# A change to a kernel

A Trainium2 kernel in raw Bass. Each change is traced through the code before it is run; then its result is given, and at the end why.

## The inputs

From the reference program:

~~~python
D_MODEL = 2048
BATCH = 1
SEQ = 256
DEPTH = 2
CHUNK = 64
N_META = 16
N_MIXERS = 2
N_S5_LAYERS = (DEPTH + 1) // 2
N_ATT_LAYERS = DEPTH // 2
EPS = 1e-6
S5_WIDTH = D_MODEL // 2
S5_GROUP = 16
S5_GROUPS = S5_WIDTH // S5_GROUP
S5_STATE = 64
DT_MIN = 1e-3
DT_MAX = 1e-1
HEAD_DIM = 64
N_HEADS = D_MODEL // HEAD_DIM
N_KV = N_HEADS // 8
GQA = N_HEADS // N_KV
Q_WIDTH = N_HEADS * HEAD_DIM
KV_WIDTH = N_KV * HEAD_DIM
WINDOW = 128
WINDOW_CHUNKS = WINDOW // CHUNK
REL_BUCKETS = 32
REL_MAX_DIST = 128
D_FF = 4 * D_MODEL
kernel_name = "hybrid_s5_swa_sink_streaming_trunk"
~~~

The reference program's inputs, by name, type and shape:

~~~text
x: float32 [1, 256, 2048]
meta_tokens: float32 [16, 2048]
norm_mix_gain: float32 [2, 2048]
norm_mlp_gain: float32 [2, 2048]
s5_w_in: float32 [1, 2048, 1024]
s5_log_dt: float32 [1, 64]
s5_a_re: float32 [1, 64, 64]
s5_a_im: float32 [1, 64, 64]
s5_b_re: float32 [1, 64, 64, 16]
s5_b_im: float32 [1, 64, 64, 16]
s5_c_re: float32 [1, 64, 16, 64]
s5_c_im: float32 [1, 64, 16, 64]
s5_d: float32 [1, 1024]
s5_w_glu: float32 [1, 1024, 1024]
s5_b_glu: float32 [1, 1024]
s5_w_out: float32 [1, 1024, 2048]
attn_w_qkv: float32 [1, 2048, 2560]
attn_q_gain: float32 [1, 64]
attn_k_gain: float32 [1, 64]
attn_sinks: float32 [1, 32]
attn_w_o: float32 [1, 2048, 2048]
rel_bias_table: float32 [32, 32]
mlp_w1: float32 [2, 2048, 8192]
mlp_w2: float32 [2, 8192, 2048]
~~~

## The kernel

This version passes the check below. Parts that the changes do not touch are left out, as marked.

~~~python
import math
from contextlib import ExitStack
import numpy as np
import concourse.bass as bass
from concourse import mybir
F32, F32R, I32 = mybir.dt.float32, mybir.dt.float32r, mybir.dt.int32
ACT, ALU, AX = mybir.ActivationFunctionType, mybir.AluOpType, mybir.AxisListType
D, NMETA, SEQ = 2048, 16, 256
L = NMETA + SEQ
KT = D // 128
DFF = 4 * D
EPS = 1e-6
WIDTH, GROUPS, GCH, STATE = D // 2, 64, 16, 64
CT = WIDTH // 128
PAIRS = GROUPS // 2
CHUNKS = L // 2
HD, NH, NKV = 64, 32, 4
CHUNK, NC = 64, SEQ // 64
# ... lines 19 to 21 left out
QKVW = D + 2 * NKV * HD
H_IN, H_GLU, H_OUT, H_MLP0 = 0, 16, 24, 40
H_QKV = H_MLP0 + 256
H_WO = H_QKV + 40
H_MLP1 = H_WO + 32
H_END = H_MLP1 + 256
G_IN, G_GLU, G_OUT, G_MLP0 = 0, 2, 4, 8
# ... lines 29 to 34 stand in the diff
REL0 = L - 1
NREL = REL0 + CHUNK
NEG = -1.0e30
# ... lines 38 to 55 left out
def trunk(nc, x, meta, g_mix, g_mlp, w_in, log_dt, a_re, a_im, b_re, b_im, c_re, c_im, d_skip,
# ... lines 57 to 60 left out
    def sem(name):
        if name not in sems:
            sems[name] = ctx.enter_context(nc.semaphore(name))
        return sems[name]
# ... lines 65 to 73 left out
    with ctx:
# ... lines 75 to 79 left out
        vecs = sb("vecs", [128, NVEC])
# ... lines 81 to 85 left out
        acc = ctx.enter_context(nc.psum_tensor("acc", [128, 8, 512], F32))
        ident, ones, block64 = cst[:, 0, :], cst[:, 1, :], cst[:, 2, :]
# ... lines 88 to 94 left out
        rbuf = at(AR, "rbuf", [128, 4, L])
        asq = at(AR + 4352, "asq", [128, 4, L])
        sqb = at(AR + 8704, "sqb", [128, 4, L])
        ssq = at(AR + 13056, "ssq", [128, 4, L])
# ... lines 99 to 102 left out
        vrow = at(AR + 75776 + 4096, "vrow", [NVEC, 128])
# ... lines 104 to 107 left out
        biast = at(A0 + 1536, "biast", [NH, NREL])
# ... lines 109 to 127 left out
        yb = at(AR + 33792 + 13056, "yb", [128, 2, L])
        tb = at(AR + 33792 + 15232, "tb", [128, L])
        ghb = at(AR + 50176 + 4352, "ghb", [128, 2, L])
        thb = at(AR + 50176 + 6528, "thb", [128, L])
        g_hi = at(HG + 17408, "g_hi", [128, CT, L], F32R)
        g_lo = at(HG + 26112, "g_lo", [128, CT, L], F32R)
# ... lines 134 to 155 left out
        o_hi = at(HG, "o_hi", [128, KT, SEQ], F32R)
        o_lo = at(HG + 17408, "o_lo", [128, KT, SEQ], F32R)
# ... lines 158 to 166 left out
        def load_half(sp, h0, i, src):
            if h0 >= RING:
                sp.wait_ge(sem("lo_split"), half(h0 - RING + 1, i))
            sp.dma_start(raw[:, h0 % RING, :, :], src).then_inc(s_raw[h0 % RING], 16)
# ... lines 171 to 182 left out
        def mm_half(pe, h0, i, bset, xh, xl, kt, cols, first, last, packed=False):
            pe.wait_ge(sem("lo_split"), half(h0 + 1, i))
            k, n_tok = h0 % RING, cols.stop - cols.start
            for n in range(4):
                for t in range(2):
                    for j, (w, xx) in enumerate(((whi, xh), (whi, xl), (wlo, xh))):
                        o = acc[:, bset + n // 2, SEQ * (n % 2):SEQ * (n % 2 + 1)] if packed \
                            else acc[:, 4 * bset + n, 0:n_tok]
                        m = nc.tensor.matmul(o, w[:, k, t, 128 * n:128 * n + 128], xx[:, kt + t, cols],
                                             start=first and t == 0 and j == 0 and not (packed and n % 2),
                                             stop=last and t == 1 and j == 2, skip_group_check=packed)
            m.then_inc(sem("half_used"), 1)
        ALLT, REAL = slice(0, L), slice(NMETA, L)
        def mm_group(pe, h0, i, g0, gi, xh, xl, halves, cols, ready=None):
            if g0 >= 2:
                pe.wait_ge(sem("group_out"), g0 - 1 if gi is None else g0 - 1 + 6 * gi)
            for j in range(halves):
                if ready:
                    ready(j)
                mm_half(pe, h0 + j, i, g0 % 2, xh, xl, 2 * j, cols, j == 0, j == halves - 1)
        def norm_act(act, k, g, cols, written):
            act.wait_ge(*written)
            for t in range(4 * g, 4 * g + 4):
                last = nc.scalar.activation(gained[k][0][:, t, cols], h[:, t, cols], ACT.Copy,
                                            scale=vecs[:, V_GAIN + 16 * k + t:V_GAIN + 16 * k + t + 1])
            last.then_inc(sem("hg_hi_ready"), 1)
            if 4 * k + g > 0:
                act.wait_ge(sem("ssq_ready"), 4 * k + g)
            nc.scalar.activation(sqb[:, :, cols], h[:, 4 * g:4 * g + 4, cols],
                                 ACT.Square).then_inc(sem("sq_ready"), 1)
        def norm_dve(dve, k, g, cols):
            dve.wait_ge(sem("hg_hi_ready"), 4 * k + g + 1)
            for t in range(4 * g, 4 * g + 4):
                last = nc.vector.scalar_tensor_tensor(
                    out=gained[k][1][:, t, cols], in0=h[:, t, cols],
# ... lines 218 to 223 stand in the diff
        def norm_pe(pe, k, bank, cols):
            n = cols.stop - cols.start
            for g in range(4):
                pe.wait_ge(sem("ssq_ready"), 4 * k + g + 1)
                m = nc.tensor.matmul(acc[:, bank, 0:n], ones, ssq[:, g, cols], start=g == 0, stop=g == 3)
            m.then_inc(sem("stat_ready"), 1)
        chain = [0]
        def link(ins):
            chain[0] += 1
            ins.then_inc(sem("dve_chain"), 1)
            nc.vector.wait_ge(sem("dve_chain"), chain[0])
# ... lines 235 to 238 left out
        def norm_rstd_dve(dve, k, cols):
            n = cols.stop - cols.start
            bank = STAT_BANK[k]
            dve.wait_ge(sem("stat_ready"), k + 1)
            nc.vector.tensor_scalar(var[:, cols], acc[:, bank, 0:n], 1.0 / D, EPS, ALU.mult,
                                    ALU.add).then_inc(sem("var_ready"), 1)
            dve.wait_ge(sem("rs0_ready"), k + 1)
            link(nc.vector.tensor_copy(rstd[:, cols], rs0[:, cols]))
            newton(rstd[:, cols], var[:, cols], rs0[:, cols])
        def norm_rstd_act(act, k, cols):
# ... lines 249 to 251 left out
            nc.scalar.activation(rs0[:, cols], rs0[:, cols], ACT.Exp, scale=-0.5).then_inc(sem("rs0_ready"), 1)
        STAT_BANK = [7, 4 * ((G_MLP0 + 1) % 2), 4 * ((G_QKV + 1) % 2), 4 * ((G_MLP1 + 1) % 2)]
        def mlp_pe(pe, H, G, layer, c, i, cols):
# ... lines 255 to 259 left out
            for g in range(2):
                def ready(j):
                    if i is None and c == 0 and g == 0 and j % 2 == 0:
                        pe.wait_ge(sem("hg_ready"), 4 * k + j // 2 + 1)
                    if i is None and c == 0 and g == 0 and j == 6:
                        pe.wait_ge(sem("group_out"), g0)
                        norm_pe(pe, k, STAT_BANK[k], cols)
# ... lines 267 to 269 left out
            for g in range(4):
                def ready(j):
                    if g == 0 and j % 2 == 0:
                        pe.wait_ge(sem("a_ready"), c_val(16 * layer + j // 2 + 1, 2))
                mm_group(pe, h0 + 16 + 4 * g, i, g0 + 2 + g, i, a_hi, a_lo, 4, atok, ready)
        def mlp_dve(dve, H, G, layer, c, i, cols, last_chunk):
# ... lines 276 to 284 left out
            for j in range(32):
                ends = {7: 0, 15: 1, 19: 2, 23: 3, 27: 4, 31: 5}.get(j)
                if ends is not None:
# ... lines 288 to 290 left out
                    src = acc[:, 4 * ((g0 + ends) % 2):4 * ((g0 + ends) % 2) + 4, 0:n]
# ... lines 292 to 297 left out
                            op0=ALU.max, op1=ALU.mult).then_inc(sem("group_out"), 1)
                    else:
                        g = ends - 2
                        dve.wait_ge(sem("group_out"), g0 + ends - 5 if i is None else g0 + ends - 5 + 6 * i)
                        dst = h[:, 4 * g:4 * g + 4, cols]
                        nc.vector.tensor_tensor(dst, dst, src, ALU.add).then_inc(sem("group_out"), 1)
# ... lines 304 to 309 left out
        def mlp_act(act, H, G, layer, c, i, cols, last_chunk):
            h0, g0 = (H + 32 * c, G + 6 * c) if i is None else (H, G)
            n = cols.stop - cols.start
            for j in range(32):
# ... lines 314 to 318 left out
                if ends in (0, 1):
                    cnt = 16 * layer + ends + (2 * c if i is None else 2 * i)
                    act.wait_ge(sem("group_out"), g0 + ends + 1 if i is None else g0 + ends + 1 + 6 * i)
                    if layer or c or ends or i is not None:
                        act.wait_ge(sem("a_ready"), cnt)
                    nc.scalar.activation(asq[:, :, 0:n], rbuf[:, :, 0:n], ACT.Square).then_inc(sem("a_sq_ready"), 1)
# ... lines 325 to 327 left out
                if last_chunk and ends is not None and ends >= 2 and layer == 0:
                    norm_act(act, 2, ends - 2, ALLT, (sem("group_out"), g0 + ends + 1))
# ... lines 330 to 334 left out
        def scale_c(eng, tt, lnk, power, re, im, done):
# ... lines 336 to 343 left out
            lnk(tt(o, o, t, ALU.add))
# ... lines 345 to 348 left out
        @block.sync
        def _(sp):
# ... lines 351 to 356 stand in the diff
                        src = w[256 * j:256 * j + 256, col0 + 512 * g:col0 + 512 * g + 512]
                        load_half(sp, h0 + halves * g + j, None, src.rearrange("(t p) n -> p t n", p=128))
            def stream_mlp(H, layer):
                with sp.Fori(0, 8) as c:
                    for g in range(2):
                        for j in range(8):
                            src = w1[layer, 256 * j:256 * j + 256, bass.ds(c * 1024 + 512 * g, 512)]
                            load_half(sp, H + 8 * g + j, c, src.rearrange("(t p) n -> p t n", p=128))
                    for g in range(4):
                        for j in range(4):
                            src = w2[layer, bass.ds(c * 1024 + 256 * j, 256), 512 * g:512 * g + 512]
                            load_half(sp, H + 16 + 4 * g + j, c, src.rearrange("(t p) n -> p t n", p=128))
            stream(H_IN, w_in[0], 2, 8)
            stream(H_GLU, w_glu[0], 2, 4)
            stream(H_OUT, w_out[0], 4, 4)
# ... lines 372 to 378 stand in the diff
                    sp.wait_ge(sem("ob_act" if tb == 0 else "ob_dve"), g + 1)
                    sp.dma_start(out[0, 128 * tb:128 * tb + 128, 512 * g:512 * g + 512],
                                 ob[:, 2 * g + tb, :]).then_inc(sem("out_landed"), 16)
            sp.wait_ge(sem("out_landed"), 8 * 16)
        @block.tensor
        def _(pe):
            tr = nc.tensor.transpose
            pe.wait_ge(sem("bias_in_landed"), 32)
# ... lines 387 to 397 stand in the diff
                for t in range(4):
                    k, bank = 4 * b + t, 4 * (b % 2) + t
                    tr(acc[:, bank, 0:NMETA], ms[:, 128 * k:128 * k + 128], ident[0:NMETA, 0:NMETA])
                    for tb in range(2):
                        m = tr(acc[:, bank, NMETA + 128 * tb:NMETA + 128 * tb + 128],
                               xs[:, tb, 128 * k:128 * k + 128], ident)
                m.then_inc(sem("x_tr"), 1)
            pe.wait_ge(sem("x_out"), 4)
# ... lines 406 to 437 left out
                    pe.wait_ge(sem("group_out"), k // 2 + 1)
# ... lines 439 to 450 left out
            def s5_in(i):
# ... lines 452 to 454 left out
                else:
                    pe.wait_ge(sem("v_read"), i)
# ... lines 457 to 464 left out
            def s5_out(i):
# ... lines 466 to 468 left out
                if i >= 2:
                    pe.wait_ge(sem("y_read"), i - 1)
# ... lines 471 to 476 left out
                for r in range(2):
                    for part in range(2):
                        for a in range(4):
                            m = nc.tensor.matmul(
                                acc[32 * a:32 * a + 32, bank, CHUNKS * r + 1:CHUNKS * (r + 1)],
# ... lines 482 to 502 stand in the diff
                        pe.wait_ge(sem("z_ready"), j // 2 + 1)
                mm_group(pe, H_OUT + 4 * g, None, G_OUT + g, None, a_hi, a_lo, 4, ALLT, ready)
            mlp_pe(pe, H_MLP0, G_MLP0, 0, 0, None, ALLT)
            with pe.Fori(1, 7) as c:
                mlp_pe(pe, H_MLP0, G_MLP0, 0, None, c, ALLT)
            mlp_pe(pe, H_MLP0, G_MLP0, 0, 7, None, ALLT)
            def kv_stats():
                pe.wait_ge(sem("group_out"), G_QKV + 1)
# ... lines 511 to 534 left out
                    pe.wait_ge(sem("s_read"), s)
# ... lines 536 to 546 left out
            def turn_probs(s):
                pe.wait_ge(sem("p_ready"), s + 1)
                if s % 2 == 0:
                    pe.wait_ge(sem("s_read"), s + 2)
# ... lines 551 to 554 left out
                tr(acc[:, 6, 128:256], pnm[:, :, :].rearrange("p a b -> p (a b)"),
                   ident).then_inc(sem("t_ready"), 1)
            def values(s):
# ... lines 558 to 561 left out
                for par in range(2):
                    rows = slice(64 * par, 64 * par + 64)
# ... lines 564 to 567 left out
                                         start=cp == 0, stop=False, skip_group_check=True)
                    for t in range(4):
                        m = nc.tensor.matmul(acc[rows, 7, 128 * t:128 * t + 128], vm[:, n, 2 * t + par, :],
# ... lines 571 to 577 stand in the diff
                if j == 2:
                    scores(2 * n + 1)
                if j == 3:
# ... lines 581 to 589 stand in the diff
                    pe.wait_ge(sem("var_ready"), 3)
                if g >= 3:
                    values(2 * (g - 3) + 1)
                if g >= 1:
                    pe.wait_ge(sem("group_out"), G_QKV + g)
                if g == 2:
                    pe.wait_ge(sem("kv_read"), 1)
                def ready(j):
                    if g == 0 and j % 2 == 0:
                        pe.wait_ge(sem("hg_ready"), 8 + j // 2 + 1)
                    if g == 0 and j == 6:
                        pe.wait_ge(sem("group_out"), G_QKV)
                        norm_pe(pe, 2, STAT_BANK[2], ALLT)
                    if g == 1 and j == 1:
                        kv_stats()
                if g == 0:
                    mm_group(pe, H_QKV, None, G_QKV, None, hg_hi, hg_lo, 8, ALLT, ready)
                    continue
                for j in range(8):
                    ready(j)
                    mm_half(pe, H_QKV + 8 * g + j, None, 0, hg_hi, hg_lo, 2 * j, REAL, j == 0, j == 7, True)
# ... lines 611 to 625 stand in the diff
            mlp_pe(pe, H_MLP1, G_MLP1, 1, 7, None, REAL)
            for g in range(4):
                if g % 2 == 0:
                    pe.wait_ge(sem("group_out"), G_MLP1 + 47 + g // 2)
                for tb in range(2):
                    for t in range(4):
                        m = tr(acc[:, (2 * g + tb + 4) % 8, 128 * t:128 * t + 128],
# ... lines 633 to 635 left out
        def _(act):
# ... lines 637 to 642 left out
            for r0, src in rows:
                act.dma_start(vrow[r0:r0 + src.shape[0], :], src).then_inc(sem("vec_landed"), 16)
            for r0, gain in ((V_QG, q_gain), (V_KG, k_gain)):
                for half_ in range(2):
                    act.dma_start(vrow[r0:r0 + 1, 64 * half_:64 * half_ + 64], gain).then_inc(sem("vec_landed"), 16)
# ... lines 648 to 650 left out
            for part, b in enumerate((b_re, b_im)):
                act.dma_start(braw[:, part, :], b[0].rearrange("(q g) p c -> q (g p c)", g=2)).then_inc(sem("b_landed"), 16)
            for part, c in enumerate((c_re, c_im)):
                for dup in range(2):
                    act.dma_start(craw[:, part, :, 64 * dup:64 * dup + 64],
                                  c[0].rearrange("(i g) c p -> (g c) i p", i=CT)).then_inc(sem("c_landed"), 16)
# ... lines 657 to 662 stand in the diff
            def turns(src, dst_half, dst_full, ready, done):
                act.wait_ge(sem(ready), 1)
                nc.scalar.activation(dst_full, src, ACT.Sin, scale=SIN_FULL)
                nc.scalar.activation(dst_half, src, ACT.Sin, scale=SIN_FULL / 2).then_inc(sem(done), 1)
# ... lines 667 to 682 left out
            def mask_u(i):
                if i == 0:
                    act.wait_ge(sem("half_used"), H_IN + 16)
                act.wait_ge(sem("group_out"), i // 4 + 1)
                if i >= 2:
                    act.wait_ge(sem("v_ready"), i - 1)
                for a in range(4):
                    op = nc.scalar.activation(um[i % 2][:, a, :], u[:, i, :], ACT.Copy,
                                              scale=mask32[:, 32 * a:32 * a + 1])
                op.then_inc(sem("um_ready"), 1)
            turns(cosb[:, :, :], cosb[:, :, :], sinb[:, :, :], "angle_ready", "angle_sines")
            mask_u(0)
            act.wait_ge(sem("angle_sines"), 1)
            nc.scalar.activation(cosb[:, :, :], cosb[:, :, :], ACT.Square).then_inc(sem("half_sq"), 1)
# ... lines 697 to 702 stand in the diff
                nc.scalar.activation(thb[:, :], tb[:, :], ACT.Tanh, scale=math.sqrt(2 / math.pi)).then_inc(sem("th_ready"), 1)
                if i + 4 < CT:
                    mask_u(i + 4)
                act.wait_ge(sem("gh_ready"), i + 1)
                nc.scalar.activation(g_hi[:, i, :], ghb[:, i % 2, :], ACT.Copy, scale=0.5).then_inc(sem("g_hi_ready"), 1)
            for j in range(8):
                split_hi(act, H_GLU + j + RING)
                if j % 4 == 3:
                    g = j // 4
                    act.wait_ge(sem("half_used"), H_GLU + j + 1)
                    if g:
                        act.wait_ge(sem("z_ready"), g)
                    for n in range(4):
                        last = nc.scalar.activation(rbuf[:, n, :], acc[:, 4 * ((G_GLU + g) % 2) + n, 0:L], ACT.Tanh,
                                                    scale=0.5, bias=hbglu[:, 4 * g + n:4 * g + n + 1])
                    last.then_inc(sem("glu_tanh"), 1)
                    act.wait_ge(sem("group_out"), G_GLU + g + 1)
                    nc.scalar.activation(a_hi[:, 4 * g:4 * g + 4, :], rbuf[:, :, :], ACT.Copy,
                                         scale=0.5).then_inc(sem("z_hi_ready"), 1)
            for j in range(16):
                split_hi(act, H_OUT + j + RING)
                if j % 4 == 3:
                    norm_act(act, 1, j // 4, ALLT, (sem("group_out"), G_OUT + j // 4 + 1))
            act.wait_ge(sem("bias_stored"), 16)
            bd = bias_dram
            for par in range(2):
                act.dma_start(bias_w[64 * par:64 * par + 64, :, :],
                              bass.AP(bd.tensor, REL0 - 2 * CHUNK + 1, [[1, 64], [NREL, NH], [1, 128]])).then_inc(sem("bias_landed"), 16)
# ... lines 731 to 739 left out
            def inverse_root(v, y, ready, n, done):
# ... lines 741 to 743 left out
                nc.scalar.activation(y, y, ACT.Exp, scale=-0.5).then_inc(sem(done), 1)
            def q_squares(n):
                act.wait_ge(sem("group_out"), G_QKV + 2 + n)
                nc.scalar.activation(qsq[:, :, :], qn[:, :, :], ACT.Square).then_inc(sem("qsq_ready"), 1)
# ... lines 748 to 764 left out
            def out_rows(s):
                n, pr = s // 2, s % 2
                act.wait_ge(sem("o_made"), s + 1)
                nc.scalar.activation(o_sb[:, 4 * n:4 * n + 4, 128 * pr:128 * pr + 128],
                                     acc[:, 7, :].rearrange("p (t q) -> p t q", t=4), ACT.Copy).then_inc(sem("o_out"), 1)
            def out_hi(n):
                act.wait_ge(sem("o_out"), 2 * n + 2)
                if n == 0:
                    act.wait_ge(sem("half_used"), H_WO)
# ... lines 774 to 783 stand in the diff
                    turned(2 * n)
                if j == 4:
# ... lines 786 to 799 stand in the diff
                    act.wait_ge(sem("group_out"), G_QKV + 1)
                    nc.scalar.activation(ksq[:, :, :], kvb[:, 0:2, :], ACT.Square).then_inc(sem("ksq_ready"), 1)
                if j % 8 == 7 and g >= 1:
# ... lines 803 to 809 stand in the diff
            out_rows(5)
            out_hi(2)
            for j in range(32):
# ... lines 813 to 820 stand in the diff
            mlp_act(act, H_MLP1, G_MLP1, 1, 7, None, REAL, True)
            for g in range(4):
# ... lines 823 to 825 left out
        def _(pool):
            pchain = [0]
            def plink(ins):
                pchain[0] += 1
# ... lines 830 to 835 stand in the diff
            pool.wait_ge(sem("bias_stored"), 16)
            for power in range(2):
                src = [bt[:, k, :, :].rearrange("p c q -> p q c") for k in range(2)] if power == 0 \
# ... lines 839 to 841 left out
                for part in range(2):
# ... lines 843 to 845 left out
                    tt(o, o, t, ALU.subtract if part == 0 else ALU.add).then_inc(sem("bc_ready"), 1)
# ... lines 847 to 849 left out
            scale_c(pool, tt, plink, 0, BRE, BIM, sem("ca1_ready"))
            pool.wait_ge(sem("ca1_ready"), 1)
            pool.wait_ge(sem("square_ready"), 1)
            scale_c(pool, tt, plink, 1, AR2, AI2, sem("ca2_ready"))
            for i in range(CT):
# ... lines 855 to 867 left out
                tt(s[:, :, 1, :], s[:, :, 1, :], bs[:, :, 0, :], ALU.add).then_inc(sem("x_ready"), 1)
            pool.wait_ge(sem("g_ready"), CT)
# ... lines 870 to 884 left out
                   ALU.mult).then_inc(sem("p_ready"), 1)
        @block.vector
# ... lines 887 to 912 stand in the diff
            def par_out(n):
                dve.wait_ge(sem("par_tr"), n + 1)
# ... lines 915 to 918 left out
                else:
                    q = n - 3
                    bank = 7 if q == 0 else 3 + q
                    dst = cc[:, q // 2, 4 * (q % 2):4 * (q % 2) + 4, :]
                    src = acc[:, bank, :].rearrange("p (t n) -> p t n", t=4)
# ... lines 924 to 1027 left out
                   ALU.mult).then_inc(sem("group_out"), 1)
# ... lines 1029 to 1042 left out
            def rotate_in(i):
# ... lines 1044 to 1052 left out
                tt(zz[:, :, :, :], vin, view(sinb[:, 4 * i:4 * i + 4, :], bcast), ALU.mult).then_inc(sem("v_read"), 1)
                dve.wait_ge(sem("v_read"), i + 1)
                tt(rot[:, :, 0, :], rot[:, :, 0, :], zz[:, :, 1, :], ALU.add)
                link(tt(rot[:, :, 1, :], rot[:, :, 1, :], zz[:, :, 0, :], ALU.subtract))
                for a in range(4):
                    for part in range(2):
                        op = v.tensor_tensor_scan(
                            out=zz[:, a, part, :], data0=view(prm[:, MAGT, 4 * i + a:4 * i + a + 1], [[0, CHUNKS]]),
                            data1=rot[:, a, part, :], initial=0.0, op0=ALU.mult, op1=ALU.add)
                op.then_inc(sem("scan_ready"), 1)
            def s5_y(i):
                dve.wait_ge(sem("y_ready"), i + 1)
                by_chunk = [[1, 2], [2, CHUNKS]]
                stt(out=view(yb[:, i % 2, :], by_chunk), in0=view(u[:, i, :], by_chunk),
# ... lines 1067 to 1076 stand in the diff
                    dve.wait_ge(sem("g_hi_ready"), i - 1)
                stt(out=ghb[:, i % 2, :], in0=thb[:, :], scalar=1.0, in1=yb[:, i % 2, :],
                    op0=ALU.add, op1=ALU.mult).then_inc(sem("gh_ready"), 1)
            def s5_low(i):
                dve.wait_ge(sem("g_hi_ready"), i + 1)
                stt(out=g_lo[:, i, :], in0=ghb[:, i % 2, :], scalar=0.5, in1=g_hi[:, i, :],
                    op0=ALU.mult, op1=ALU.subtract).then_inc(sem("g_ready"), 1)
            for s in range(CT + 3):
                if s < CT:
# ... lines 1086 to 1088 left out
                if 3 <= s:
                    s5_gelu(s - 3)
                if 2 <= s <= CT + 1:
# ... lines 1092 to 1097 stand in the diff
                    g = j // 4
# ... lines 1099 to 1108 stand in the diff
            def residual(G, g, cols):
                n = cols.stop - cols.start
                dst = h[:, 4 * g:4 * g + 4, cols]
                tt(dst, dst, acc[:, 4 * ((G + g) % 2):4 * ((G + g) % 2) + 4, 0:n], ALU.add).then_inc(sem("group_out"), 1)
# ... lines 1113 to 1123 left out
            def q_root(n):
                dve.wait_ge(sem("q_stat"), n + 1)
                var_q, root, t = small[:, 14:16, :], small[:, 12:14, :], small[:, 16:18, :]
                ts(var_q, acc[:, 7, 0:16].rearrange("p (c h) -> p c h", c=2), EPS, None,
                   ALU.add).then_inc(sem("qv_ready"), 1)
# ... lines 1129 to 1133 left out
            def softmax_max(s):
# ... lines 1135 to 1142 left out
                tt(p[:, :, 128:KEYS], acc[:, 6, 0:128].rearrange("p (h k) -> p h k", k=NMETA),
                   view(root, [[1, HEADS], [0, NMETA]]), ALU.mult).then_inc(sem("s_read"), 1)
                dve.wait_ge(sem("s_read"), s + 1)
# ... lines 1146 to 1153 left out
                tt(small[:, b + 2, :], sk, small[:, b + 1, :], ALU.add).then_inc(sem("max_ready"), 1)
            def softmax_den(s):
                b = 6 * (s % 2)
                dve.wait_ge(sem("exp_ready"), s + 1)
                link(tt(small[:, b + 3, :], small[:, b + 3, :], small[:, b + 4, :], ALU.add))
                v.reciprocal(small[:, b + 5, :], small[:, b + 3, :]).then_inc(sem("rden_ready"), 1)
            def out_low(n):
                dve.wait_ge(sem("o_hi_ready"), n + 1)
# ... lines 1162 to 1168 stand in the diff
                        dve.wait_ge(sem("sink_landed"), 16)
                    q_root(n)
                    softmax_max(2 * n)
                if j == 1:
                    softmax_den(2 * n)
                if j == 2:
# ... lines 1175 to 1187 stand in the diff
                        tt(kvb[:, :, :], acc[:, b:b + 4, 0:L], view(rstd[:, :], [[0, 4], [1, L]]),
                           ALU.mult).then_inc(sem("group_out"), 1)
                        dve.wait_ge(sem("group_out"), G_QKV + 1)
# ... lines 1191 to 1193 left out
                        v.tensor_copy(vmd[:, :, :, :], view(kvb[:, 2:4, 0:NMETA], [[L, 2], [0, HEADS], [1, NMETA]])
                                      ).then_inc(sem("v_spread"), 1)
                    else:
                        if g > 1:
                            dve.wait_ge(sem("s_ready"), 2 * g - 2)
                        tt(qn[:, :, :].rearrange("p t (c q) -> p (t c) q", q=CHUNK)[:, :, ::-1],
                           acc[:, 0:2, :].rearrange("p b (c q) -> p (b c) q", q=CHUNK),
                           view(rstd[:, REAL], [[0, 4], [1, SEQ]]), ALU.mult).then_inc(sem("group_out"), 1)
                split_lo(dve, H_QKV + j + RING)
                if j == 9:
                    dve.wait_ge(sem("kv_stat"), 1)
                    ts(kv_[:, :, :], acc[:, 4:6, 0:L], EPS, None, ALU.add).then_inc(sem("kv_mean"), 1)
                    v.tensor_copy(vw[:, :, :, :].rearrange("p c (t n) d -> p t c (n d)", t=2),
                                  acc[:, 6:8, :].rearrange("p t (c e) -> p t c e", c=NC))
                    for t in range(2):
# ... lines 1209 to 1215 stand in the diff
                        ps = slice(64 * (n % 2), 64 * (n % 2) + 64)
                        for dst, src in ((slice(0, NMETA), slice(0, NMETA)), (slice(NMETA + CHUNK, None), slice(NMETA, L))):
                            op = stt(out=kk[ps, n, n % 2, dst], in0=kvb[ps, n // 2, src], scalar=vecs[ps, V_KG:V_KG + 1],
                                     in1=ky[ps, n // 2, src], op0=ALU.mult, op1=ALU.mult)
                    op.then_inc(sem("kk_half"), 1)
                if g >= 2:
                    attend(g - 2, j % 8)
# ... lines 1223 to 1239 stand in the diff
            mlp_dve(dve, H_MLP1, G_MLP1, 1, 7, None, REAL, True)
            for g in range(4):
                dve.wait_ge(sem("out_tr"), 2 * g + 2)
# ... lines 1243 to 1260 left out
~~~

## The check

Each version is built for the chip and then run in the instruction-level simulator with its race detector on. The run must end, and the outputs must be finite and agree with the reference within bounds. A version can fail by a data race, a semaphore race, a deadlock, NaN or inf, wrong values, a read of memory that it has not written, or a refusal by the build. The simulator fills memory that was never written with NaN and refuses most reads of bytes that still belong to an earlier tile.

## Change 1, to the kernel above

~~~diff
--- before.py
+++ after.py
@@ -29,6 +29,10 @@
 G_QKV = G_MLP0 + 48
 G_WO = G_QKV + 5
 G_MLP1 = G_WO + 4
+WO_ORDER = [(g, j) for g in (0, 1) for j in range(6)] + [(g, j) for g in (0, 1) for j in (6, 7)] \
+    + [(g, j) for g in (2, 3) for j in range(8)]
+WO_ENDS = {WO_ORDER.index((g, 7)): g for g in range(4)}
+WO_BANK = [0, 4, 0, 2]
 MAGIC = 12582912.0
 MAGIC12 = MAGIC / 4096
 V_GAIN, V_D, V_BGLU, V_QG, V_KG, NVEC = 0, 64, 72, 80, 81, 82
@@ -218,6 +222,8 @@
                     scalar=vecs[:, V_GAIN + 16 * k + t:V_GAIN + 16 * k + t + 1],
                     in1=gained[k][0][:, t, cols], op0=ALU.mult, op1=ALU.subtract)
             last.then_inc(sem("hg_ready"), 1)
+            if k == 0:
+                return
             dve.wait_ge(sem("sq_ready"), 4 * k + g + 1)
             nc.vector.tensor_reduce(out=ssq[:, g, cols], in_=sqb[:, :, cols].rearrange("p t n -> p n t"),
                                     axis=AX.X, op=ALU.add).then_inc(sem("ssq_ready"), 1)
@@ -351,6 +357,7 @@
             for tb in range(2):
                 sp.dma_start(xs[:, tb, :], x[0, 128 * tb:128 * tb + 128, :]).then_inc(sem("x_landed"), 16)
             sp.dma_start(ms[:, :], meta).then_inc(sem("x_landed"), 16)
+            sp.wait_ge(sem("vec_landed"), 16 * 10)
             def stream(h0, w, n_groups, halves, col0=0):
                 for g in range(n_groups):
                     for j in range(halves):
@@ -372,7 +379,9 @@
             stream_mlp(H_MLP0, 0)
             stream(H_QKV, w_qkv[0], 1, 8, D)
             stream(H_QKV + 8, w_qkv[0], 4, 8)
-            stream(H_WO, w_o[0], 4, 8)
+            for k, (g, j) in enumerate(WO_ORDER):
+                src = w_o[0, 256 * j:256 * j + 256, 512 * g:512 * g + 512]
+                load_half(sp, H_WO + k, None, src.rearrange("(t p) n -> p t n", p=128))
             stream_mlp(H_MLP1, 1)
             for g in range(4):
                 for tb in range(2):
@@ -387,11 +396,11 @@
             m = nc.tensor.matmul(acc[0:NH, 7, 0:NREL], tbl[:, :], oh[:, :], start=True, stop=True)
             m.then_inc(sem("start_tr"), 1)
             pe.wait_ge(sem("cst_landed"), 16)
-            pe.wait_ge(sem("vec_landed"), 16 * 10)
-            tr(acc[:, 6, 0:NVEC], vrow[:, :], ident[0:NVEC, 0:NVEC]).then_inc(sem("start_tr"), 1)
             pe.wait_ge(sem("x_landed"), 48)
             for b in range(4):
                 if b == 1:
+                    pe.wait_ge(sem("vec_landed"), 16 * 10)
+                    tr(acc[:, 6, 0:NVEC], vrow[:, :], ident[0:NVEC, 0:NVEC]).then_inc(sem("start_tr"), 1)
                     pe.wait_ge(sem("start_out"), 2)
                 if b >= 2:
                     pe.wait_ge(sem("x_out"), b - 1)
@@ -482,21 +491,25 @@
                                 ca[:, r, part, i, 32 * a:32 * a + 32], st[i % 2][:, a, part, 0:CHUNKS - 1],
                                 start=False, stop=part == 1, skip_group_check=True)
                 m.then_inc(sem("y_ready"), 1)
+            def glu_half(j):
+                pe.wait_ge(sem("g_ready"), 2 * j + 2)
+                mm_half(pe, H_GLU + j, None, G_GLU % 2, g_hi, g_lo, 2 * j, ALLT, j == 0, j == 3)
             for step in range(CT + 2):
                 if step < CT:
                     s5_in(step)
                 if step == 0:
                     responses()
+                if step == CT:
+                    pe.wait_ge(sem("v_read"), CT)
+                    glu_half(0)
+                    glu_half(1)
+                if step == CT + 1:
+                    glu_half(2)
                 if step >= 2:
                     s5_out(step - 2)
-            pe.wait_ge(sem("v_read"), CT)
-            for g in range(2):
-                if g == 1:
-                    pe.wait_ge(sem("y_read"), CT)
-                def ready(j):
-                    if g == 0:
-                        pe.wait_ge(sem("g_ready"), 2 * j + 2)
-                mm_group(pe, H_GLU + 4 * g, None, G_GLU + g, None, g_hi, g_lo, 4, ALLT, ready)
+            glu_half(3)
+            pe.wait_ge(sem("y_read"), CT)
+            mm_group(pe, H_GLU + 4, None, G_GLU + 1, None, g_hi, g_lo, 4, ALLT)
             for g in range(4):
                 def ready(j):
                     if g == 0 and j % 2 == 0:
@@ -571,7 +584,6 @@
                                              ptm[:, :], start=False, stop=True, skip_group_check=True)
                 m.then_inc(sem("o_made"), 1)
             def attend(n, j):
-                last = n == NKV - 1
                 if j == 0:
                     q_stat(n)
                     scores(2 * n)
@@ -581,9 +593,9 @@
                     turn_probs(2 * n)
                 if j == 4:
                     values(2 * n)
-                if j == (5 if last else 6):
+                if j == 6:
                     turn_probs(2 * n + 1)
-                if j == 5 and last:
+                if j == 7 and n == NKV - 1:
                     values(2 * n + 1)
             for g in range(5):
                 if g == 1:
@@ -611,15 +623,19 @@
                     if g >= 2:
                         attend(g - 2, j)
             values(5)
-            for g in range(4):
-                if g != 1:
-                    pe.wait_ge(sem("group_out"), G_WO + (g - 1 if g else 0))
-                for j in range(8):
-                    if g == 0 and j % 2 == 0:
-                        pe.wait_ge(sem("o_ready"), j // 2 + 1)
-                    mm_half(pe, H_WO + 8 * g + j, None, 2 * (g % 2), o_hi, o_lo, 2 * j, slice(0, SEQ), j == 0, j == 7, True)
+            for k, (g, j) in enumerate(WO_ORDER):
+                if j == 0:
                     if g == 0:
-                        attend(3, j)
+                        pe.wait_ge(sem("group_out"), G_WO)
+                    if g == 1:
+                        pe.wait_ge(sem("s_read"), 8)
+                    if g == 2:
+                        pe.wait_ge(sem("group_out"), G_WO + 1)
+                if g == 0 and j % 2 == 0:
+                    pe.wait_ge(sem("o_ready"), j // 2 + 1)
+                mm_half(pe, H_WO + k, None, WO_BANK[g], o_hi, o_lo, 2 * j, slice(0, SEQ), j == 0, j == 7, True)
+                if k < 8:
+                    attend(3, k)
             mlp_pe(pe, H_MLP1, G_MLP1, 1, 0, None, REAL)
             with pe.Fori(1, 7) as c:
                 mlp_pe(pe, H_MLP1, G_MLP1, 1, None, c, REAL)
@@ -657,6 +673,7 @@
             act.dma_start(sinkb[:, :], bass.AP(sinks.tensor, sinks.offset, [[0, 128], [1, NH]])).then_inc(sem("sink_landed"), 16)
             act.wait_ge(sem("start_out"), 1)
             act.dma_start(bias_dram, biast[:, :]).then_inc(sem("bias_stored"), 16)
+            act.wait_ge(sem("start_out"), 2)
             for g in range(4):
                 norm_act(act, 0, g, ALLT, (sem("x_out"), g + 1))
                 split_hi(act, g)
@@ -697,6 +714,11 @@
             for i in (1, 2, 3):
                 mask_u(i)
             for i in range(CT):
+                act.wait_ge(sem("y_read"), i + 1)
+                if i:
+                    act.wait_ge(sem("th_ready"), i)
+                nc.scalar.activation(tb[:, :], yb[:, i % 2, :], ACT.Square,
+                                     scale=math.sqrt(0.044715)).then_inc(sem("ysq_ready"), 1)
                 act.wait_ge(sem("t_made"), i + 1)
                 if i:
                     act.wait_ge(sem("gh_ready"), i)
@@ -774,10 +796,6 @@
                 nc.scalar.activation(o_hi[:, 4 * n:4 * n + 4, :], o_sb[:, 4 * n:4 * n + 4, :],
                                      ACT.Copy).then_inc(sem("o_hi_ready"), 1)
             def attend(n, j):
-                last = n == NKV - 1
-                if j == 0:
-                    if n and not last:
-                        out_rows(2 * n - 1)
                 if j == 1:
                     exps(2 * n)
                 if j == 3:
@@ -786,14 +804,13 @@
                     exps(2 * n + 1)
                 if j == 5:
                     out_rows(2 * n)
-                if j == (5 if last else 6):
+                if j == 6:
                     turned(2 * n + 1)
-                if last and j == 5:
-                    out_rows(7)
-                    out_hi(3)
             for j in range(40):
-                if j == 7:
+                if j == 6:
                     norm_rstd_act(act, 2, ALLT)
+                if j % 8 == 0 and j >= 24:
+                    out_rows(2 * (j // 8 - 3) + 1)
                 split_hi(act, H_QKV + j + RING)
                 g = j // 8
                 if j == 7:
@@ -803,7 +820,7 @@
                     q_squares(g - 1)
                 if g >= 2:
                     attend(g - 2, j % 8)
-                if j == 10:
+                if j == 9:
                     inverse_root(kv_[:, :, :], ky[:, :, :], "kv_mean", 1, "k_root")
             out_hi(0)
             out_hi(1)
@@ -813,8 +830,11 @@
                 split_hi(act, H_WO + j + RING)
                 if j < 8:
                     attend(3, j)
-                if j % 8 == 7:
-                    norm_act(act, 3, j // 8, REAL, (sem("group_out"), G_WO + j // 8 + 1))
+                if j == 8:
+                    out_rows(7)
+                    out_hi(3)
+                if j in WO_ENDS:
+                    norm_act(act, 3, WO_ENDS[j], REAL, (sem("group_out"), G_WO + WO_ENDS[j] + 1))
             mlp_act(act, H_MLP1, G_MLP1, 1, 0, None, REAL, False)
             with act.Fori(1, 7) as c:
                 mlp_act(act, H_MLP1, G_MLP1, 1, None, c, REAL, False)
@@ -830,6 +850,10 @@
                 ins.then_inc(sem("pool_chain"), 1)
                 pool.wait_ge(sem("pool_chain"), pchain[0])
             tt = nc.gpsimd.tensor_tensor
+            for g in range(4):
+                pool.wait_ge(sem("sq_ready"), g + 1)
+                plink(tt(sqb[:, 0:2, :], sqb[:, 0:2, :], sqb[:, 2:4, :], ALU.add))
+                tt(ssq[:, g, :], sqb[:, 0, :], sqb[:, 1, :], ALU.add).then_inc(sem("ssq_ready"), 1)
             pool.wait_ge(sem("par_out"), 3)
             plink(nc.gpsimd.memset(bp[:, :, :, :], 0.0))
             pool.wait_ge(sem("factor_ready"), 1)
@@ -887,26 +911,26 @@
         def _(dve):
             v = nc.vector
             tt, ts, stt = v.tensor_tensor, v.tensor_scalar, v.scalar_tensor_tensor
+            def x_out(b):
+                dve.wait_ge(sem("x_tr"), b + 1)
+                v.tensor_copy(h[:, 4 * b:4 * b + 4, :], acc[:, 4 * (b % 2):4 * (b % 2) + 4, 0:L]).then_inc(sem("x_out"), 1)
+            dve.wait_ge(sem("start_tr"), 1)
+            v.tensor_copy(biast[:, :], acc[0:NH, 7, 0:NREL]).then_inc(sem("start_out"), 1)
+            x_out(0)
+            dve.wait_ge(sem("start_tr"), 2)
+            v.tensor_copy(vecs[:, :], acc[:, 6, 0:NVEC]).then_inc(sem("start_out"), 1)
+            x_out(1)
             dve.wait_ge(sem("par_landed"), 48)
             v.tensor_copy(prow[:, 2, :].rearrange("q (g p) -> q g p", g=2),
                           view(dtrow[:, :], [[1, 2], [0, STATE]])).then_inc(sem("dt_spread"), 1)
-            dve.wait_ge(sem("start_tr"), 1)
-            v.tensor_copy(biast[:, :], acc[0:NH, 7, 0:NREL]).then_inc(sem("start_out"), 1)
-            dve.wait_ge(sem("start_tr"), 2)
-            v.tensor_copy(vecs[:, :], acc[:, 6, 0:NVEC]).then_inc(sem("start_out"), 1)
-            def x_out(b):
-                dve.wait_ge(sem("x_tr"), b + 1)
-                v.tensor_copy(h[:, 4 * b:4 * b + 4, :], acc[:, 4 * (b % 2):4 * (b % 2) + 4, 0:L]).then_inc(sem("x_out"), 1)
-            x_out(0)
-            x_out(1)
             x_out(2)
+            dve.wait_ge(sem("start_out"), 2)
             norm_dve(dve, 0, 0, ALLT)
             split_lo(dve, 0)
             x_out(3)
             for g in range(1, 4):
                 norm_dve(dve, 0, g, ALLT)
                 split_lo(dve, g)
-            dve.wait_ge(sem("start_out"), 2)
             ts(hbglu[:, :], vecs[:, V_BGLU:V_BGLU + 8], 0.5, None, ALU.mult)
             link(stt(out=vecs[:, V_KG:V_KG + 1], in0=vecs[:, V_QG:V_QG + 1], scalar=HD ** -0.5,
                      in1=vecs[:, V_KG:V_KG + 1], op0=ALU.mult, op1=ALU.mult))
@@ -1067,10 +1091,10 @@
                     scalar=vecs[:, V_D + i:V_D + i + 1],
                     in1=view(acc[:, 4 + i % 2, 0:L], [[CHUNKS, 2], [1, CHUNKS]]),
                     op0=ALU.mult, op1=ALU.add).then_inc(sem("y_read"), 1)
-                dve.wait_ge(sem("y_read"), i + 1)
-                link(tt(tb[:, :], yb[:, i % 2, :], yb[:, i % 2, :], ALU.mult))
-                link(ts(tb[:, :], tb[:, :], 0.044715, 1.0, ALU.mult, ALU.add))
-                tt(tb[:, :], tb[:, :], yb[:, i % 2, :], ALU.mult).then_inc(sem("t_made"), 1)
+            def s5_cubic(i):
+                dve.wait_ge(sem("ysq_ready"), i + 1)
+                stt(out=tb[:, :], in0=tb[:, :], scalar=1.0, in1=yb[:, i % 2, :],
+                    op0=ALU.add, op1=ALU.mult).then_inc(sem("t_made"), 1)
             def s5_gelu(i):
                 dve.wait_ge(sem("th_ready"), i + 1)
                 if i >= 2:
@@ -1092,6 +1116,8 @@
                     s5_y(s - 2)
                 if 3 <= s:
                     s5_low(s - 3)
+                if 2 <= s <= CT + 1:
+                    s5_cubic(s - 2)
             for j in range(8):
                 split_lo(dve, H_GLU + j + RING)
                 if j % 4 == 3:
@@ -1099,10 +1125,10 @@
                     if g:
                         dve.wait_ge(sem("z_ready"), 1)
                     dve.wait_ge(sem("g_ready"), CT)
-                    tt(asq[:, :, :], g_hi[:, 4 * g:4 * g + 4, :], g_lo[:, 4 * g:4 * g + 4, :], ALU.add)
+                    link(tt(asq[:, :, :], g_hi[:, 4 * g:4 * g + 4, :], g_lo[:, 4 * g:4 * g + 4, :], ALU.add))
                     dve.wait_ge(sem("glu_tanh"), g + 1)
-                    link(ts(rbuf[:, :, :], rbuf[:, :, :], 1.0, None, ALU.add))
-                    tt(rbuf[:, :, :], rbuf[:, :, :], asq[:, :, :], ALU.mult).then_inc(sem("group_out"), 1)
+                    stt(out=rbuf[:, :, :], in0=rbuf[:, :, :], scalar=1.0, in1=asq[:, :, :],
+                        op0=ALU.add, op1=ALU.mult).then_inc(sem("group_out"), 1)
                     dve.wait_ge(sem("z_hi_ready"), g + 1)
                     stt(out=a_lo[:, 4 * g:4 * g + 4, :], in0=rbuf[:, :, :], scalar=0.5,
                         in1=a_hi[:, 4 * g:4 * g + 4, :], op0=ALU.mult, op1=ALU.subtract).then_inc(sem("z_ready"), 1)
@@ -1162,7 +1188,6 @@
                 rows = (slice(None), slice(4 * n, 4 * n + 4))
                 tt(o_lo[rows], o_sb[rows], o_hi[rows], ALU.subtract).then_inc(sem("o_ready"), 1)
             def attend(n, j):
-                last = n == NKV - 1
                 if j == 0:
                     if n == 0:
                         dve.wait_ge(sem("bias_landed"), 96)
@@ -1175,13 +1200,11 @@
                     softmax_max(2 * n + 1)
                 if j == 4:
                     softmax_den(2 * n + 1)
-                if j == 5 and last:
-                    out_low(3)
             for j in range(40):
                 g = j // 8
+                if j == 6:
+                    norm_rstd_dve(dve, 2, ALLT)
                 if j % 8 == 7:
-                    if g == 0:
-                        norm_rstd_dve(dve, 2, ALLT)
                     dve.wait_ge(sem("half_used"), H_QKV + j + 1)
                     b = 4 * ((G_QKV + g) % 2)
                     if g == 0:
@@ -1209,7 +1232,7 @@
                         op = tt(vm[:, 2 * t:2 * t + 2, :, :], view(acc[:, 4 + t, 384:512], [[HD, 2], [0, HEADS], [1, HD]]),
                                 view(mask8, [[0, 2], [1, HEADS], [0, HD]]), ALU.mult)
                     op.then_inc(sem("kv_read"), 1)
-                if j == 11:
+                if j == 10:
                     dve.wait_ge(sem("k_root"), 1)
                     newton(ky[:, :, :], kv_[:, :, :], ksq[:, :, :])
                     for n in range(NKV):
@@ -1223,17 +1246,19 @@
             for m in range(3):
                 out_low(m)
             for j in range(32):
-                if j % 8 == 7:
+                if j in WO_ENDS:
+                    g = WO_ENDS[j]
                     dve.wait_ge(sem("half_used"), H_WO + j + 1)
-                    g, b = j // 8, 2 * (j // 8 % 2)
                     dst = h[:, 4 * g:4 * g + 4, REAL]
-                    tt(dst, dst, acc[:, b:b + 2, :].rearrange("p b (t n) -> p (b t) n", t=2),
+                    tt(dst, dst, acc[:, WO_BANK[g]:WO_BANK[g] + 2, :].rearrange("p b (t n) -> p (b t) n", t=2),
                        ALU.add).then_inc(sem("group_out"), 1)
                 split_lo(dve, H_WO + j + RING)
                 if j < 8:
                     attend(3, j)
-                if j % 8 == 7:
-                    norm_dve(dve, 3, j // 8, REAL)
+                if j == 9:
+                    out_low(3)
+                if j in WO_ENDS:
+                    norm_dve(dve, 3, WO_ENDS[j], REAL)
             mlp_dve(dve, H_MLP1, G_MLP1, 1, 0, None, REAL, False)
             with dve.Fori(1, 7) as c:
                 mlp_dve(dve, H_MLP1, G_MLP1, 1, None, c, REAL, False)
~~~

### Trace

1. Hunks in order.
- Constants: `WO_ORDER`, `WO_ENDS`, `WO_BANK`.
- `norm_dve`: returns early for k=0, without `sq_ready` wait or `ssq` write.
- SP: waits `vec_landed` 160 before streaming; the w_o halves follow `WO_ORDER`.
- PE start: the `vrow` transpose (bank 6) moves into b==1.
- PE S5/GLU: `glu_half` interleaved with `s5_out`; banks 0-3 and 4/5.
- PE `attend`: `turn_probs(7)` at 6, `values(7)` at 7. PE w_o loop: banks 0,1 / 4,5 / 0,1 / 2,3.
- ACT: waits `start_out` 2; new Square into `tb`; `out_rows`, `out_hi(3)`, `norm_rstd_act`, `inverse_root` and `norm_act(3)` shift.
- Pool: sums `sqb` into `ssq` for k=0.
- DVE: start reordered; `s5_cubic`; fused GLU; `norm_rstd_dve` at 6, `kk` at 10, `out_low(3)` at 9, residuals at `WO_ENDS`.

2. Start. PE order is bias matmul (bank 7), b=0 transposes (banks 0-3), `vrow` into bank 6, `start_out` 2, then b=1 into banks 4-7. DVE order is `biast`, `x_out(0)`, `vecs`, `x_out(1)`. Can this cycle? PE's wait for 2 needs `x_out(0)`, which needs only `x_tr` 1, already incremented at the end of b=0. Banks 6 and 7 are read before b=1 overwrites them. b=2 waits `x_out` 1 and b=3 waits 2. No cycle.

3. `vecs` now comes after `x_out(0)`, so does `norm_act(0,0)` read it unwritten? ACT adds `act.wait_ge(sem("start_out"), 2)` and DVE waits the same before `norm_dve`. `hbglu` follows on DVE. The later `dt_spread` needs only `par_landed`; the PE lines printed up to `x_out` 4 do not wait on it. SP's 160 equals the count PE already used, and ACT's ten loads are printed before its waits on DVE.

4. Pool sum. For g=0: ACT writes Square to `sqb`, `sq_ready`=1; Pool adds halves in place, `plink` waits for completion, then `ssq[:, 0, :]` and `ssq_ready`=1. ACT at g=1 waits `ssq_ready` 1 before rewriting `sqb`. At g=3 it waits 3; at k=1, g=0 it waits 4. The operands are F32 SBUF tiles, and the Trainium skill (GPSIMD reference) bars that engine from PSUM. Each partition stays on its own core, and the `plink` wait covers the reuse.

5. `ssq_ready` has two incrementers, Pool (1-4) and DVE (from 5). Could a wait for 4 be met by DVE? DVE's first increment needs `sq_ready` 5, which ACT gives after `ssq_ready` 4. The increments are ordered. DVE's k=1 overwrite of `ssq` also follows the k=0 reads: DVE's `norm_rstd_dve` waits on `stat_ready`. Whether a set-up tile of DVE shares the bytes of `sqb` is in left-out lines.

6. S5 cubic. ACT for i: wait `y_read` i+1, own `th_ready` i, write `tb`, `ysq_ready`; DVE: `tb=(tb+1)*yb`, `t_made`; ACT: Tanh. i=0: first write follows `s5_y(0)`, as DVE's did. i=1: Square waits for Tanh 0, the last reader of `tb`. `yb[i%2]` is rewritten by `s5_y(i+2)`, after DVE waited `ysq_ready` i+1 in `s5_cubic(i)`. Values: Square with scale sqrt(0.044715) gives 0.044715y², so the result is y+0.044715y³, as before.

7. Does the added ACT→DVE wait close a cycle? At s=5, DVE runs `s5_gelu(2)` (`gh_ready` 3), `s5_y(3)`, `s5_low(2)` (needs `g_hi_ready` 3), then `s5_cubic(3)`, which needs Square 3. ACT reaches Square 3 after `g_hi` 2, which needed `gh_ready` 3, already given. `mask_u(6)` inside ACT's i=2 needs `v_ready` 5, from `s5_in(4)`, which precedes `s5_out(3)` on PE. At s=10, gelu and low of 7 need only Tanh 7. No cycle.

8. GLU interleave. Halves 0-3 need `lo_split` for 16..19. The start splits halves 0..3 and later loops split `+ RING`, consistent with RING=4; the GLU loop's first split is half 20, so 16..19 come earlier. Step 8: `g_ready` 2 and 4, from `s5_low(1)` at s=4 and `s5_low(3)` at s=6; s=6 needs `y_ready` 5, `s5_out(4)` at PE step 6. Step 9: `g_ready` 6 is `s5_low(5)` at s=8, whose preceding `s5_y(6)` needs `s5_out(6)`, step 8. Half 3 needs `s5_low(7)` at s=10, after `s5_out(7)`. No cycle.

9. Banks: G_GLU=2, so `glu_half` uses 0-3, after `v_read` 8. `s5_y` reads banks 4 and 5, so the open groups lie in different banks and one's start flag cannot clear the other's bits, as the Trainium skill's PSUM page describes. The dropped `group_out` 1 wait was met earlier: `mask_u(0)` waits for it. Group 1 keeps `y_read` 8 and uses 4-7.

10. GLU fusion: `asq` is linked before the stt reads it; `glu_tanh` covers `rbuf`. (tanh+1)*asq matches the old two instructions.

11. QKV shifts. PE runs `norm_pe` before half 6; DVE and ACT at j=6 wait for it before splitting half 10. PE needs only halves 0..5 until then, split at j≤1. `inverse_root` at 9 needs `kv_mean`, given by DVE at j=9 after split 13, whose high part ACT has already issued. DVE j=10 needs `k_root`, given before ACT's j=10. `out_rows(1)` and `(3)` land at j=24 and 32; `values(1)` and `(3)` run at the starts of g=3 and g=4.

12. `WO_ORDER`: k=0-5 is g0 j0-5, 6-11 g1 j0-5, 12-13 g0 j6-7, 14-15 g1 j6-7. `WO_ENDS`={13:0, 15:1, 23:2, 31:3}, so `group_out` still rises in group order. SP and PE use the same list.

13. Rows of o: through k=11, 2*j+t is at most 11, covered by `o_ready` 3. k=12 waits `o_ready` 4, from `out_low(3)` at DVE j=9. That needs ACT's `out_hi(3)` at j=8, which needs `values(7)` at k=7. Splits for DVE j=9 need PE through k=9, before the `o_ready` 4 wait. No cycle.

14. w_o banks. g1 opens 4,5 at k=6 after `s_read` 8, from `softmax_max(7)` at DVE j=2, well before. Does `turn_probs(7)`, issued after half 6, write 4 or 5? Its printed transpose goes to bank 6; the other destinations are left out. Previously g1 used 2,3 without a wait, after all attention. The wait chosen fits scores in 4,5 and turned probabilities in 2,3, though this is not printed. g3 uses 2,3 from k=24, after attention. g2 reuses 0,1 after `group_out` 62.

15. MLP1: G_MLP1=65, first group in 4-7, waits 64, so w_o group 1 (63) is read. `norm_pe(3)` in bank 0 waits 65; the second group on 0-3 also waits 65. `norm_act(3,0)` at ACT j=13 waits for DVE's residual, issued after `out_low(3)`. At j=15, DVE's norm 0 precedes residual 1, and ACT's norm 0 precedes norm 1: consistent.

16. No printed line gives a failure. The riskiest access is g1's accumulation in banks 4,5 during the last attention steps, closed for the scores by `pe.wait_ge(sem("s_read"), 8)`; the left-out transpose destinations and tile aliases remain the risk. The forecast is a pass, with a race as the leading alternative.

Verdict before the run: it passes the check (chance of passing: 77 in 100).

### Result

The version passed the check.

## Why change 1 passed

A near version failed with a data race:

~~~text
RaceCondition: Single-core race (core 0)
READ(asq) without proper synchronization with prior op WRITE(asq) which is DVE instruction #268, but this READ is only synchronized with DVE instructions through #263.
Prior Instruction I-11921 : DVE TensorTensor wait:S[g_ready]>=8 out=[dt.float32@asq_set:[[1088, 128], [1, 1088]]] in=[dt.float32r@g_hi_set:[[2176, 128], [1, 1088]], dt.float32r@g_lo_set:[[2176, 128], [1, 1088]]] op=AluOpType.add 
[cut]
~~~

From that version to this one (the hunks that bear on the fault; 13 others are left out):

~~~diff
--- before.py
+++ after.py
@@ -1119,5 +1126,5 @@
                         dve.wait_ge(sem("z_ready"), 1)
                     dve.wait_ge(sem("g_ready"), CT)
-                    tt(asq[:, :, :], g_hi[:, 4 * g:4 * g + 4, :], g_lo[:, 4 * g:4 * g + 4, :], ALU.add)
+                    link(tt(asq[:, :, :], g_hi[:, 4 * g:4 * g + 4, :], g_lo[:, 4 * g:4 * g + 4, :], ALU.add))
                     dve.wait_ge(sem("glu_tanh"), g + 1)
                     stt(out=rbuf[:, :, :], in0=rbuf[:, :, :], scalar=1.0, in1=asq[:, :, :],
~~~

The weakest place is the GLU fusion on DVE. The first version ran the add into `asq`, then `link(ts(rbuf[:, :, :], rbuf[:, :, :], 1.0, None, ALU.add))`, then the multiply reading `asq`. The link's wait on the `ts`, a later DVE instruction, covered the earlier `asq` write too. Fusing the `ts` into the `stt` removes that link. What remains is `dve.wait_ge(sem("glu_tanh"), g + 1)`, a semaphore that ACT raises after Tanh, which says nothing about the DVE add.

The near version had exactly that: a bare `tt(asq…)`. The message names the pair's write, DVE instruction #268 with `wait:S[g_ready]>=8`, and says the read is synchronized only through #263. The printed reader of `asq` after that write is the fused `stt`.

The passing version writes `link(tt(asq[:, :, :], …))`, so `dve_chain` waits for the add itself. The deciding rule comes from the message, and the Trainium skill's Vector engine page agrees: without a wait or an explicit drain between two consecutive DVE instructions, a read by the second of what the first wrote is not safe, and the DRAIN after every DVE op does not make it so. The reordered `WO_ORDER` hunks bear no part in that message; the printed waits before their banks are reused are `group_out` 61 for group 0, `s_read` 8 for group 1 and `group_out` 62 for group 2, and group 3 has none of its own.

On a chip. No chip run of this version is shown, and a pass in the simulator leaves that open.

The trace in hindsight. The forecast was right. Step 10 decided it: "`asq` is linked before the stt reads it". It did not list the link lost with the removed `ts`, which is why the new one is needed. One clause of step 7 is too narrow: gelu and low of 7 do not "need only Tanh 7", since `s5_gelu(7)` also waits for `g_hi_ready` 6 and `s5_low(7)` for `g_hi_ready` 8, which ACT gives after `gh_ready` 8; the step's conclusion that there is no cycle stands. No other step is contradicted by the printed code. Step 14 left open where `turn_probs(7)` writes besides bank 6, and step 5 whether a set-up tile shares the bytes of `sqb`; both rested on left-out lines, as did step 7's `v_ready` 5 from `s5_in(4)`. The pass settles the first two for the simulator's checker only. Step 16 ranked the `s_read` 8 access as riskiest, but the near version's run shows the `asq` read failing without its link.

To carry over. When two DVE instructions are fused and one of them carried a chain wait, list every earlier write on that engine which the wait also covered, and check that before its reader each still has a wait that covers it, or an explicit drain; a wait on another engine's semaphore, such as `glu_tanh`, does not replace it where that engine has not itself waited for the write before it raises the semaphore.
